# A change to a kernel

A Trainium2 kernel in raw Bass. Each change is traced through the code before it is run; then its result is given, and at the end why.

## The inputs

From the reference program:

~~~python
D_MODEL = 1024
BATCH = 1
SEQ = 512
DEPTH = 4
N_MIXERS = 3
N_A_LAYERS = (DEPTH + 2) // 3
N_B_LAYERS = (DEPTH + 1) // 3
N_C_LAYERS = DEPTH // 3
HEAD_DIM = 64
EPS = 1e-6
A_GROUPS = ((128, 1), (512, 4), (2048, 16))
A_N_GROUPS = len(A_GROUPS)
A_HEADS = 8
A_BLOCK = 128
A_IN = 3 * A_N_GROUPS * A_HEADS * HEAD_DIM
A_OUT = A_HEADS * HEAD_DIM
B_HEADS = 16
B_KV_HEADS = 4
B_IDX_HEADS = 8
B_IDX_DIM = 64
B_TOPK_MAX = 256
B_BLOCK = 128
B_SPLITS = (B_HEADS * HEAD_DIM, B_KV_HEADS * HEAD_DIM, B_KV_HEADS * HEAD_DIM,
            B_IDX_HEADS * B_IDX_DIM, B_IDX_DIM, B_IDX_HEADS)
B_IN = sum(B_SPLITS)
B_OUT = B_HEADS * HEAD_DIM
C_HEADS = 8
C_KDIM = 128
C_VDIM = 128
C_CONV = 4
C_CHUNK = 64
C_CONV_CH = 2 * C_HEADS * C_KDIM + C_HEADS * C_VDIM
C_SPLITS = (C_CONV_CH, C_HEADS * C_VDIM, C_HEADS, C_HEADS)
C_IN = sum(C_SPLITS)
C_OUT = C_HEADS * C_VDIM
D_FF = 4 * D_MODEL
NUM_BUCKETS = 32
MAX_DISTANCE = 2048
A_BIAS_COLS = A_N_GROUPS * A_HEADS
def setup_inputs(seed: int = 0) -> dict:
    key = jax.random.key(seed)
    ks = jax.random.split(key, 21)
    def nrm(k, shape, scale):
        return jax.random.normal(k, shape, jnp.float32) * scale
    def gain(k, shape):
        return 1.0 + 0.05 * jax.random.normal(k, shape, jnp.float32)
    dt = jnp.exp(jax.random.uniform(ks[20], (N_C_LAYERS, C_HEADS), jnp.float32, math.log(1e-3), math.log(1e-1)))
    return {
        'x': nrm(ks[0], (BATCH, SEQ, D_MODEL), 1.0),
        'rel_bias': nrm(ks[1], (NUM_BUCKETS, N_BIAS_COLS), 0.5),
        'norm_mix': gain(ks[2], (DEPTH, D_MODEL)),
        'norm_mlp': gain(ks[3], (DEPTH, D_MODEL)),
        'mlp_w1': nrm(ks[4], (DEPTH, D_MODEL, D_FF), D_MODEL ** -0.5),
        'mlp_w2': nrm(ks[5], (DEPTH, D_FF, D_MODEL), D_FF ** -0.5),
        'a_w_in': nrm(ks[6], (N_A_LAYERS, D_MODEL, A_IN), D_MODEL ** -0.5),
        'a_q_gain': gain(ks[7], (N_A_LAYERS, HEAD_DIM)),
        'a_k_gain': gain(ks[8], (N_A_LAYERS, HEAD_DIM)),
        'a_w_out': nrm(ks[9], (N_A_LAYERS, A_OUT, D_MODEL), A_OUT ** -0.5),
        'b_w_in': nrm(ks[10], (N_B_LAYERS, D_MODEL, B_IN), D_MODEL ** -0.5),
        'b_q_gain': gain(ks[11], (N_B_LAYERS, HEAD_DIM)),
        'b_k_gain': gain(ks[12], (N_B_LAYERS, HEAD_DIM)),
        'b_w_out': nrm(ks[13], (N_B_LAYERS, B_OUT, D_MODEL), B_OUT ** -0.5),
        'c_w_in': nrm(ks[14], (N_C_LAYERS, D_MODEL, C_IN), D_MODEL ** -0.5),
        'c_conv_w': nrm(ks[15], (N_C_LAYERS, C_CONV, C_CONV_CH), C_CONV ** -0.5),
        'c_a_log': jnp.log(jax.random.uniform(ks[16], (N_C_LAYERS, C_HEADS), jnp.float32, 1.0, 16.0)),
        'c_dt_bias': jnp.log(jnp.expm1(dt)),
        'c_o_gain': gain(ks[17], (N_C_LAYERS, C_VDIM)),
        'c_w_out': nrm(ks[18], (N_C_LAYERS, C_OUT, D_MODEL), C_OUT ** -0.5),
    }
def setup_inputs(seed=0):
    import zlib
    import numpy as np
    out = dict(_drawn_inputs(seed))
    spreads = {}
    factors = {'a_q_gain': 4.203, 'a_k_gain': 4.045, 'b_q_gain': 8.0, 'b_k_gain': 8.0, 'c_o_gain': 3.905}
    for name, (base, spread) in spreads.items():
        noise = np.random.default_rng([zlib.crc32(name.encode()), seed]).standard_normal(out[name].shape)
        drawn = base * np.exp(spread * noise) if base else spread * noise
        out[name] = __import__('jax').numpy.asarray(drawn.astype(out[name].dtype))
    for name, factor in factors.items():
        out[name] = (out[name] * factor).astype(out[name].dtype)
    return out
~~~

## The kernel

This version passes the check below. Parts that the changes do not touch are left out, as marked.

~~~python
import math
from contextlib import ExitStack
import concourse.bass as bass
import numpy as np
from concourse import mybir
F32 = mybir.dt.float32
F32R = mybir.dt.float32r
ALU = mybir.AluOpType
ACT = mybir.ActivationFunctionType
AX = mybir.AxisListType
P = 128
TOK = 512
NB = TOK // P
DM = 1024
CT = DM // P
# ... lines 16 to 20 left out
HD = 64
# ... lines 22 to 25 left out
C_HEADS = 8
BUCKETS = 32
# ... lines 28 to 30 left out
RW = TOK + P
# ... lines 32 to 42 left out
LEVELS = 7
NMASK = M_LEVEL + LEVELS
COMMON_MASKS = 4
# ... lines 46 to 64 left out
def trunk(nc, x_in, rel_bias, params, c_gates, masks, bucket_rows, bias_mask, mlp_w1, mlp_w2,
          a_w_in, a_w_out, b_w_in, b_w_out, c_w_in, c_w_out, out, layers=range(DEPTH)):
    CHUNKS = [c for c in plan() if c[1] in layers]
# ... lines 68 to 71 left out
    raw_value, at = [], [0, 0]
# ... lines 73 to 77 left out
    with ExitStack() as ctx:
        def sb(name, shape, dt=F32):
            return ctx.enter_context(nc.sbuf_tensor(name, shape, dt))
        def sem(name):
            return ctx.enter_context(nc.semaphore(name))
# ... lines 83 to 91 left out
        ident, ones, halves, causal = (com[:, k, :] for k in range(COMMON_MASKS))
# ... lines 93 to 113 left out
        bank = [ctx.enter_context(nc.psum_tensor(f"bank{k}", [P, TOK], F32)) for k in range(8)]
# ... lines 115 to 120 left out
        x_turned, x_added = sem("x_turned"), sem("x_added")
# ... lines 122 to 142 left out
        gate_exp, cols_turned, cols_copied = sem("gate_exp"), sem("cols_turned"), sem("cols_copied")
        last_spread, cmask_loaded, col_exp = sem("last_spread"), sem("cmask_loaded"), sem("col_exp")
        conv_step, conv_done, tanh_done, silu_done = sem("conv_step"), sem("conv_done"), sem("tanh_done"), sem("silu_done")
        csq_done, csum_done, cln_done, crs_done = sem("csq_done"), sem("csum_done"), sem("cln_done"), sem("crs_done")
# ... lines 147 to 152 stand in the diff
        wt_done, wt_copied = sem("wt_done"), sem("wt_copied")
        vn_done, vn_copied, ds_done, state_done = sem("vn_done"), sem("vn_copied"), sem("ds_done"), sem("state_done")
        o_done, osq_done, osum_done, oln_done, ors_done = (sem("o_done"), sem("osq_done"), sem("osum_done"),
# ... lines 156 to 158 left out
        counts = dict(s=0, t=0, v=0, y=0, tm=0)
# ... lines 160 to 196 left out
        def attention_steps(i):
            U, skew, pending = units_of(i), SKEW[KINDS[i]], None
            low = None
            for s in range(len(U) + skew):
                if s < len(U):
                    yield "scores", U[s], s
# ... lines 203 to 205 left out
                if k and k % 8 == 0:
                    low = pair_of(i, k // 8 - 1)
# ... lines 208 to 222 stand in the diff
            return [u for u in units if u["i"] == i]
# ... lines 224 to 289 left out
        gc_col, beta_col, g_last, e_last, k_decay, beta_g = (cols() for _ in range(6))
# ... lines 291 to 294 left out
        csq, ors, on = sq, em, ss
# ... lines 296 to 298 left out
        qn, kn, qe, grow, decay, qkd, at = (four() for _ in range(7))
        atl = [four() for _ in range(3)]
        Tm, Um, Wm = four(), four(), four()
        v_beta, k_beta, k_dec, wt = four(), four(), four(), four()
        vn = [part(P) for _ in range(2)]
        state = part(P)
        m_decay, m_last = cmask[:, 0, :], cmask[:, 1, :]
        m_level = [cmask[:, 2 + k, :] for k in range(LEVELS)]
        gz, ge, gu, gl_, gd, gr = (m.rearrange("p c n -> p (c n)")[0:C_HEADS, :] for m in (*atl, Tm, Um, Wm))
        def by_block(m):
# ... lines 309 to 315 stand in the diff
        def flat(m):
            return m.rearrange("p c n -> p (c n)")
        def bk4(k):
            return bank[k][:].rearrange("p (c n) -> p c n", c=NB)
        def halves_of(m, k, second):
            v = m.rearrange("p c (b z s) -> p c b z s", z=2, s=1 << k)
# ... lines 322 to 330 stand in the diff
        negmax = [small[:, 16 + k:17 + k] for k in range(4)]
# ... lines 332 to 343 left out
        def qk_of(u, g):
            rows = slice(HD * u["half"], HD * u["half"] + HD)
# ... lines 346 to 366 left out
        def _(sp):
            def load(n, k, dst, src):
                sp.dma_start(dst, src).then_inc(raw_loaded[n % 2], 16)
            def rows(w, c0, cols, kt=CT, r0=0):
# ... lines 371 to 452 left out
        def _(pool):
            def split(n, kt, value=None):
# ... lines 455 to 457 left out
                nc.gpsimd.tensor_tensor(w_lo[s][:, 0:kt, :], raw[s][:, 0:kt, :], w_hi[s][:, 0:kt, :].bitcast(F32),
                                        ALU.subtract).then_inc(w_lo_done, 1)
# ... lines 460 to 462 left out
            def qk_scale(kind, Q, dst):
                pool.wait_ge(qrs_done, Q + 1)
                nc.gpsimd.tensor_tensor(dst, dst, mem[kind]["rs"], ALU.mult).then_inc(qk_ready, 1)
            def mixer_a(i):
                n0, n1, Q = first_chunk["av", i], first_chunk["aqk", i], q_first[i]
# ... lines 468 to 482 left out
            def mixer_b(i):
                n0, Q = first_chunk["bkw", i], q_first[i]
                pool.wait_ge(copied, copy_first[i] + 1)
                pool.wait_ge(rs_done, 2 * list(layers).index(i) + 1)
                nc.gpsimd.tensor_tensor(bki, bki, rs, ALU.mult).then_inc(ki_ready, 1)
# ... lines 488 to 508 left out
            def mixer_c(i):
                n0 = first_chunk["cab", i]
                for k in range(3):
# ... lines 512 to 522 stand in the diff
                        split_ahead(n0 + 3 + 2 * h)
                        split_ahead(n0 + 4 + 2 * h)
            nc.gpsimd.memset(eps_col[:], EPS).then_inc(scaled, 1)
            nc.gpsimd.memset(eps2_col[:], EPS * EPS).then_inc(scaled, 1)
            for n in range(2):
                split(n, CHUNKS[n][3])
# ... lines 529 to 539 left out
        def _(act):
            def rounding(n, kt, raw_v=None, lin_v=None):
                s = n % 2
                raw_v = raw_value[n] if raw_v is None else raw_v
                lin_v = 2 * n - 2 if lin_v is None else lin_v
                act.wait_ge(raw_loaded[s], raw_v)
                if not isinstance(lin_v, int) or lin_v > 0:
                    act.wait_ge(lin_done, lin_v)
                nc.scalar.activation(w_hi[s][:, 0:kt, :], raw[s][:, 0:kt, :], ACT.Copy).then_inc(w_hi_done, 1)
            def round_ahead(m):
                if m + 2 < N:
                    rounding(m + 2, CHUNKS[m + 2][3])
            def prepare(m, c, x0):
                act.wait_ge(x_added, x0 + c + 1)
                gain = norm_gain(m) + c
                nc.scalar.activation(h_hi[:, c, :], x[:, c, :], ACT.Copy, scale=par[:, gain:gain + 1]).then_inc(hh_done, 1)
# ... lines 556 to 579 left out
            def hidden(j, g):
# ... lines 581 to 585 left out
                nc.scalar.activation(g_hi[:, j, :], gsq[j % 2], ACT.Copy).then_inc(gh_done, 1)
# ... lines 587 to 608 left out
            def copy_tile(t, dst, src, **kw):
                act.wait_ge(lin_done, t + 1)
                nc.scalar.activation(dst, src, ACT.Copy, **kw).then_inc(copied, 1)
            def qk_tile(kind, t, Q, dst, gain, query):
# ... lines 613 to 619 left out
                nc.scalar.activation(blocks(dst), src, ACT.Copy, scale=par[:, gain:gain + 1]).then_inc(q_evac, 1)
# ... lines 621 to 662 left out
            def mixer_a(li, i):
                n0, n1, Q, U = first_chunk["av", i], first_chunk["aqk", i], q_first[i], units_of(i)
# ... lines 665 to 691 left out
            def copy_piece(u, p):
# ... lines 693 to 698 left out
                nc.scalar.activation(mem[u["kind"]]["pt"][v % 2][:, 0:n], bank[4 + t % 2][:, 0:n],
                                     ACT.Copy).then_inc(pt_copied, 1)
            def mixer_b(li, i):
# ... lines 702 to 709 left out
                for k in range(4):
# ... lines 711 to 713 left out
                    if k == 0:
                        act.wait_ge(iw_turned, 1)
                        nc.scalar.activation(bw.rearrange("p b n -> p (b n)"), bank[4][:, 0:NB * B_IDX],
                                             ACT.Copy).then_inc(iw_ready, 1)
# ... lines 718 to 745 left out
            def y_copy_round(h):
# ... lines 747 to 749 left out
                nc.scalar.activation(by_block(byf), reversed_blocks(bank[4 + h["yt"] % 2][:]), ACT.Copy).then_inc(pt_copied, 1)
                y_round(h)
            def c_tanh(i, items):
                for h, k in items:
                    n = tanh_index(h, k)
                    if n >= 2:
                        act.wait_ge(silu_done, n - 1)
                    if k < 3:
                        act.wait_ge(conv_done, 3 * h + k + 1)
                        src = cy[h % 2][k]
                    else:
                        act.wait_ge(copied, copy_first[i] + 2 + 4 * h + 4)
                        src = cg[h % 2]
                    nc.scalar.activation(cth[n % 2], src, ACT.Tanh).then_inc(tanh_done, 1)
            def mixer_c(li, i):
                n0, n1 = first_chunk["cab", i], first_chunk["chd", i]
# ... lines 766 to 776 left out
                nc.scalar.activation(ge, ge, ACT.Exp, scale=-1.0).then_inc(gate_exp, 1)
                nc.scalar.activation(neg_a[C8, :], gate_in[C8, 0:1], ACT.Exp).then_inc(gate_exp, 1)
# ... lines 779 to 796 stand in the diff
                    for k in range(2):
                        act.wait_ge(silu_done, tanh_index(h, k) + 1)
                        nc.scalar.activation(csq[k], cy[h % 2][k], ACT.Square).then_inc(csq_done, 1)
# ... lines 800 to 803 left out
                def norms(h):
                    for k in range(2):
                        act.wait_ge(cln_done, 2 * h + k + 1)
                        nc.scalar.activation(crs[k], crs[k], ACT.Exp, scale=-0.5).then_inc(crs_done, 1)
# ... lines 808 to 813 stand in the diff
                    nc.scalar.activation(grow, bk4(2), ACT.Exp).then_inc(grow_done, 1)
                    act.wait_ge(age_done, h + 1)
                    nc.scalar.activation(decay, decay, ACT.Exp).then_inc(decay_done, 1)
                    act.wait_ge(t_turned, h + 1)
                    nc.scalar.activation(Tm, bk4(2), ACT.Copy).then_inc(t_init, 1)
                    for k in range(1, LEVELS):
                        act.wait_ge(w_done, 6 * h + k)
                        nc.scalar.activation(Wm, bk4(3), ACT.Copy).then_inc(w_copied, 1)
                        if k == 2 and nxt:
                            round_ahead(n1 + 2 * h + 2)
                    if nxt:
# ... lines 825 to 841 stand in the diff
                    act.wait_ge(osum_done, h + 1)
                    nc.scalar.activation(ors, bank[3][:], ACT.Ln, bias=eps_col[:], scale=1.0 / P).then_inc(oln_done, 1)
                    act.wait_ge(oln_done, h + 1)
                    nc.scalar.activation(ors, ors, ACT.Exp, scale=-0.5).then_inc(ors_done, 1)
                    act.wait_ge(y32_done, h + 1)
                    nc.scalar.activation(g_hi[:, h, :], on, ACT.Copy).then_inc(yh_done, 1)
                    if nxt:
                        round_ahead(n1 + 2 * h + 3)
            act.preload_act_table_set("natural_log_exp_and_others")
            act.wait_ge(const_loaded, 80)
            nc.scalar.activation(par[:, G_AQ:G_AQ + 2], par[:, G_AQ:G_AQ + 2], ACT.Copy, scale=HD ** -0.5).then_inc(scaled, 1)
            nc.scalar.activation(par[:, G_BQ:G_BQ + 1], par[:, G_BQ:G_BQ + 1], ACT.Copy, scale=HD ** -0.5).then_inc(scaled, 1)
            nc.scalar.activation(par[:, G_CONV:NPARAM], par[:, G_CONV:NPARAM], ACT.Copy, scale=0.5).then_inc(scaled, 1)
# ... lines 855 to 864 stand in the diff
                (mixer_a, mixer_b, mixer_c)[KINDS[i]](li, i)
# ... lines 866 to 869 left out
        def _(dve):
            def sum_square(m, c):
                if c == 0:
                    return
                dve.wait_ge(sq_done, 8 * m + c + 1)
                if c >= 2:
                    dve.wait_ge(ss_added, 7 * m + c - 1)
                nc.vector.tensor_tensor(ss, sq[0] if c == 1 else ss, sq[c % 2], ALU.add).then_inc(ss_added, 1)
            def low_x(m, c):
                gain = norm_gain(m) + c
                dve.wait_ge(hh_done, 8 * m + c + 1)
                nc.vector.scalar_tensor_tensor(h_lo[:, c, :], x[:, c, :], par[:, gain:gain + 1],
                                               h_hi[:, c, :].bitcast(F32), ALU.mult, ALU.subtract).then_inc(hl_done, 1)
            def residual(t0, x0, m):
                for c in range(CT):
                    dve.wait_ge(lin_done, t0 + c + 1)
                    nc.vector.tensor_tensor(x[:, c, :], x[:, c, :], lin_bank[(t0 + c) % 2][:], ALU.add).then_inc(x_added, 1)
                    if m is not None:
                        dve.wait_ge(x_added, x0 + c + 1)
                        low_x(m, c)
                        sum_square(m, c)
            def hidden(t, g):
                for j in range(8):
# ... lines 893 to 895 left out
                    nc.vector.scalar_tensor_tensor(relu_t[j % 2], lin_bank[j % 2][:], 0.0, rs, ALU.max,
                                                   ALU.mult).then_inc(relu_done, 1)
                    dve.wait_ge(gh_done, g[j + 1])
                    nc.vector.tensor_tensor(g_lo[:, j, :], gsq[j % 2], g_hi[:, j, :].bitcast(F32),
                                            ALU.subtract).then_inc(gl_done, 1)
            def mlp(li, i, m):
                T, G, X = 2 * first_chunk["mlp", i], 8 * QUARTERS * li, added(li, True)
                dve.wait_ge(rs_done, 2 * li + 2)
                with dve.Fori(0, QUARTERS - 1) as q:
# ... lines 905 to 907 left out
                    for c in range(CT):
                        dve.wait_ge(lin_done, t[8 + c + 1])
                        nc.vector.tensor_tensor(x[:, c, :], x[:, c, :], lin_bank[c % 2][:], ALU.add).then_inc(x_added, 1)
# ... lines 911 to 914 left out
            def logits(u):
# ... lines 916 to 933 left out
                dve.wait_ge(l_done, u["s0"] + len(u["pieces"]))
                nc.vector.tensor_reduce(out=negmax[k], in_=mx[k][:, 0:len(u["pieces"])], op=ALU.max, axis=AX.X,
                                        negate=True).then_inc(negmax_done, 1)
# ... lines 937 to 950 left out
            def outputs(u):
# ... lines 952 to 956 left out
                nc.vector.tensor_scalar(mem[u["kind"]]["y"][:, u["b"], HD * u["half"]:HD * u["half"] + HD],
                                        bank[6][:, 0:HD], rinv[k], None, ALU.mult).then_inc(y_done, 1)
            def y_low(h):
                dve.wait_ge(yh_done, h["y"] + 1)
                nc.vector.tensor_tensor(g_lo[:, h["f"], :], mem[h["kind"]]["yf"], g_hi[:, h["f"], :].bitcast(F32),
                                        ALU.subtract).then_inc(yl_done, 1)
# ... lines 963 to 967 left out
            def mixer_a(li, i):
                Q = q_first[i]
# ... lines 970 to 986 left out
            def mixer_b(li, i):
# ... lines 988 to 990 left out
                def index_sums(pieces):
                    for p in pieces:
                        b, hd = 3 - p // 8, p % 8
                        n = P * (b + 1)
                        dve.wait_ge(idx_relu, p + 1)
                        w = bw[:, b, hd:hd + 1]
                        if hd == 0:
                            nc.vector.tensor_scalar(score[b], brelu[p % 2][:, 0:n], w, None, ALU.mult).then_inc(idx_acc, 1)
                        else:
                            dve.wait_ge(idx_acc, p)
                            nc.vector.scalar_tensor_tensor(score[b], brelu[p % 2][:, 0:n], w, score[b], ALU.mult,
                                                           ALU.add).then_inc(idx_acc, 1)
                def top(b, rounds):
                    if 0 in rounds:
                        dve.wait_ge(idx_acc, 8 * (4 - b))
                        nc.vector.tensor_tensor(score[b][:, P * b:P * b + P], score[b][:, P * b:P * b + P], causal,
                                                ALU.add).then_inc(topk_step, 1)
                        step[0] += 1
                    for _ in rounds:
                        dve.wait_ge(topk_step, step[0])
                        nc.vector.max(best, score[b]).then_inc(topk_step, 1)
                        dve.wait_ge(topk_step, step[0] + 1)
                        nc.vector.match_replace(out=score[b], in_to_replace=best, in_values=score[b],
                                                imm_value=TAKEN).then_inc(topk_step, 1)
                        step[0] += 2
                    if ROUNDS - 1 in rounds:
# ... lines 1017 to 1031 stand in the diff
                    elif what == "weigh" and p == u["tp"] - 1:
                        outputs(u)
                    elif what == "low":
                        y_low(u)
            def c_copy(i, h, k):
                dve.wait_ge(lin_done, 2 * first_chunk["chd", i] + 4 * h + k + 1)
                b = lin_bank[k % 2][:]
                if k < 3:
                    t = 3 * h + k
                    if t >= 2:
                        dve.wait_ge(conv_done, t - 1)
                    nc.vector.tensor_tensor(cx[t % 2], b, rs, ALU.mult).then_inc(copied, 1)
                else:
                    nc.vector.scalar_tensor_tensor(cg[h % 2], b, 0.5, rs, ALU.mult, ALU.mult).then_inc(copied, 1)
            def conv_steps(i, h, k, steps):
                t = 3 * h + k
                y, xt = cy[h % 2][k], cx[t % 2]
                for s in steps:
                    w = par[:, G_CONV + (3 - s) * 3 * C_HEADS + k * C_HEADS + h:][:, 0:1]
                    if s == 0:
                        dve.wait_ge(copied, copy_first[i] + 2 + 4 * h + k + 1)
                        nc.vector.tensor_scalar(y, xt, w, None, ALU.mult).then_inc(conv_step, 1)
                    else:
                        dve.wait_ge(conv_step, 3 * t + s)
                        nc.vector.scalar_tensor_tensor(y[:, s:], xt[:, :TOK - s], w, y[:, s:], ALU.mult,
                                                       ALU.add).then_inc(conv_step if s < 3 else conv_done, 1)
            def silu(h, k):
                n = tanh_index(h, k)
                dve.wait_ge(tanh_done, n + 1)
                y = cy[h % 2][k] if k < 3 else cg[h % 2]
                nc.vector.scalar_tensor_tensor(y, cth[n % 2], 1.0, y, ALU.add, ALU.mult).then_inc(silu_done, 1)
            def c_gates_steps(i):
# ... lines 1064 to 1070 left out
                nc.vector.tensor_tensor(beta_row[C8, :], lin_bank[0][C8, :], rs[C8, :], ALU.mult).then_inc(copied, 1)
                dve.wait_ge(lin_done, 2 * first_chunk["cab", i] + 2)
                nc.vector.tensor_tensor(gz, lin_bank[1][C8, :], rs[C8, :], ALU.mult).then_inc(copied, 1)
# ... lines 1074 to 1081 stand in the diff
                dve.wait_ge(gate_exp, 4)
                nc.vector.tensor_scalar(gu, ge, 1.0, None, ALU.add).then_inc(gate_ln, 1)
                dve.wait_ge(gate_ln, 1)
# ... lines 1085 to 1090 stand in the diff
                link(nc.vector.scalar_tensor_tensor(gd, gd, 0.0, ge, ALU.is_equal, ALU.mult))
                link(nc.vector.tensor_tensor(gr, gr, gd, ALU.add))
                link(nc.vector.scalar_tensor_tensor(gr, gz, 0.0, gr, ALU.max, ALU.add))
                link(nc.vector.tensor_scalar(gr, gr, neg_a[C8, :], -1.0, ALU.mult, ALU.mult))
                for c in range(NB):
                    ins = nc.vector.tensor_tensor_scan(gc_row[C8, P * c:P * c + P], ones[C8, :], gr[:, P * c:P * c + P],
                                                       0.0, ALU.mult, ALU.add)
                ins.then_inc(gates_ready, 1)
# ... lines 1099 to 1111 stand in the diff
                dve.wait_ge(col_exp, 2)
                nc.vector.tensor_tensor(k_decay, bank[4][:, 0:32].rearrange("p (c h) -> p c h", c=NB), gc_col,
                                        ALU.subtract).then_inc(col_exp, 1)
                def normed(h):
                    dve.wait_ge(crs_done, 2 * h + 2)
                    nc.vector.scalar_tensor_tensor(flat(qn), cy[h % 2][0], float(P) ** -0.5, crs[0], ALU.mult, ALU.mult)
                    nc.vector.tensor_tensor(flat(kn), cy[h % 2][1], crs[1], ALU.mult).then_inc(qkn_done, 1)
                def keys_scaled(h):
                    dve.wait_ge(kv_turned, h + 1)
                    nc.vector.tensor_tensor(v_beta, bk4(5), spread(beta_col, h), ALU.mult)
                    nc.vector.tensor_tensor(k_beta, bk4(4), spread(beta_g, h), ALU.mult)
                    if h == 0:
                        dve.wait_ge(col_exp, 4)
# ... lines 1125 to 1131 stand in the diff
                for h in range(C_HEADS):
                    nxt = h + 1 < C_HEADS
                    dve.wait_ge(grow_done, h + 1)
                    for c in range(NB):
                        ins = nc.vector.scalar_tensor_tensor(decay[:, c, :], bk4(2)[:, c, :], gc_col[:, c, h:h + 1],
                                                             m_decay, ALU.subtract, ALU.add)
                    ins.then_inc(age_done, 1)
                    dve.wait_ge(qkn_done, h + 1)
                    nc.vector.tensor_tensor(qe, qn, grow, ALU.mult).then_inc(qe_done, 1)
                    dve.wait_ge(kk_done, h + 1)
                    dve.wait_ge(decay_done, h + 1)
# ... lines 1143 to 1152 stand in the diff
                            a = halves_of(Tm, k, False)
                            nc.vector.tensor_tensor(a, a, packed(6, k), ALU.subtract).then_inc(t_done, 1)
                        a = halves_of(Um, k, True)
                        nc.vector.tensor_tensor(a, a, packed(7, k), ALU.subtract).then_inc(u_done, 1)
                        for tile, steps in beside[k] if nxt else ():
                            if steps is None:
# ... lines 1159 to 1172 stand in the diff
                                                           ALU.add).then_inc(state_done, 1)
                    if nxt:
                        normed(h + 1)
                    dve.wait_ge(ors_done, h + 1)
                    nc.vector.scalar_tensor_tensor(on, bank[2][:], par[:, G_CO:G_CO + 1], ors, ALU.mult,
                                                   ALU.mult).then_inc(on_done, 1)
                    dve.wait_ge(on_done, h + 1)
                    dve.wait_ge(silu_done, tanh_index(h, 3) + 1)
                    nc.vector.tensor_tensor(on, on, cg[h % 2], ALU.mult).then_inc(y32_done, 1)
# ... lines 1182 to 1184 left out
                    nc.vector.tensor_tensor(g_lo[:, h, :], on, g_hi[:, h, :].bitcast(F32), ALU.subtract).then_inc(yl_done, 1)
                    if nxt:
                        c_copy(i, h + 1, 3)
# ... lines 1188 to 1191 left out
                                    bmask_sb[0:BIAS_COLS, TOK:RW], ALU.add).then_inc(bias_added, 1)
# ... lines 1193 to 1201 stand in the diff
                mlp(li, i, 2 * li + 2 if li + 1 < len(layers) else None)
# ... lines 1203 to 1208 left out
        def _(pe):
            def product(n, t, acts, kt, lo, hi, act_sem, act0, tok):
# ... lines 1211 to 1225 left out
                lo, hi = lo * len(steps) // 24, hi * len(steps) // 24
# ... lines 1227 to 1230 left out
                for k in range(lo, hi):
                    o, lhsT, rhs, c, start, stop = steps[k]
                    if act_sem is not None and (k == 0 or steps[k - 1][3] < c) :
# ... lines 1234 to 1251 left out
            def out_proj(li, i):
                n0 = first_chunk["out", i]
                kt = CHUNKS[n0][3]
                for k in range(4):
                    for j in range(2):
                        lo = 24 * (kt - 1) // kt if k == 0 else 0
                        product(n0 + k, 2 * (n0 + k) + j, (g_hi, g_lo), kt, lo, 24, yl_done, y_first[i], None)
            def mlp_quarter(n, v_h, v_lo, v_x, v_relu, v_g):
                for k in range(8):
                    s = (n + k) % 2
                    for j in range(2):
# ... lines 1263 to 1265 left out
                        if t < 2:
                            pe.wait_ge(x_added, v_x[t - 1])
                        elif t < 10:
                            pe.wait_ge(relu_done, v_relu[t - 1])
                        else:
                            pe.wait_ge(x_added, v_x[t - 9])
# ... lines 1272 to 1334 left out
            def attention(i, fill):
                step, part, parts = 0, 0, 1
                for what, u, s in attention_steps(i):
                    if what == "scores":
                        step, part = s, 0
                        U = units_of(i)
# ... lines 1341 to 1352 left out
            def mixer_a(li, i):
                n0, n1, Q = first_chunk["av", i], first_chunk["aqk", i], q_first[i]
# ... lines 1355 to 1359 left out
                def tile(n, k, lo, hi):
                    product(n + k // 2, 2 * n + k, H, CT, lo, hi, None, 0, None)
                for k in range(6):
                    tile(n1, k, 0, 12)
                    if k:
# ... lines 1365 to 1370 stand in the diff
                    if s >= 8 * A_PAIRS:
                        return
                    if f + 1 == A_PAIRS:
                        if part == 0 and k >= 2:
                            out_ahead(i, (k - 2) // 3, 6 * ((k - 2) % 3), 6 * ((k - 2) % 3) + 6)
                        return
# ... lines 1377 to 1383 stand in the diff
                n0, Q = first_chunk["bkw", i], q_first[i]
                t0 = 2 * n0
                product(n0, t0, H, CT, 0, 24, hl_done, 16 * li, None)
                norm(2 * li, True)
                product(n0, t0 + 1, H, CT, 0, 24, None, 0, None)
                for k in range(4):
                    product(n0 + 1 + k // 2, t0 + 2 + k, H, CT, 0, 24, None, 0, None)
# ... lines 1391 to 1415 left out
                def fill(s, part, parts):
                    k = s - 8 * (B_HEADS // 2 - 1)
                    if part == 0 and 0 <= k < 8:
                        out_ahead(i, k // 4, 6 * (k % 4), min(6 * (k % 4) + 6, 21))
                attention(i, fill)
            def mixer_c(li, i):
                n0, n1 = first_chunk["cab", i], first_chunk["chd", i]
# ... lines 1423 to 1426 left out
                def fill(h, lo, hi):
                    if h == C_HEADS:
                        for j in range(2):
                            a, z = (min(max(v - 48 * j, 0), 48) * 21 // 48 for v in (lo, hi))
                            if a < z:
                                out_ahead(i, j, a, z)
                    else:
                        for k in range(4):
# ... lines 1435 to 1451 stand in the diff
                        if k == 1:
                            pe.wait_ge(wt_copied, h) if h else pe.wait_ge(col_exp, 3)
                        nc.tensor.matmul(bank[3 + k][:], ones, csq[k], start=True, stop=True).then_inc(csum_done, 1)
                def key_products(h):
                    pe.wait_ge(qkn_done, h + 1)
                    for c in range(NB):
                        nc.tensor.matmul(bk4(6)[:, c, :], kn[:, c, :], kn[:, c, :], start=True, stop=True)
# ... lines 1459 to 1471 left out
                for h in range(C_HEADS):
# ... lines 1473 to 1482 left out
                    pe.wait_ge(u_done, 7 * h + 1)
                    for c in range(NB):
                        mm = nc.tensor.transpose(bk4(2)[:, c, :], Um[:, c, :], ident)
                    mm.then_inc(t_turned, 1)
                    filler(FILL["t"])
                    for k in range(1, LEVELS):
                        if k == 1:
# ... lines 1490 to 1496 stand in the diff
                        filler(FILL_W[k])
                        pe.wait_ge(w_copied, 6 * h + k)
                        pe.wait_ge(u_done, 7 * h + k)
                        for c in range(NB):
                            if k < LEVELS - 1:
                                nc.tensor.matmul(packed(6, k)[:, c], Um[:, c, :], halves_of(Wm, k, False)[:, c],
                                                 start=True, stop=True)
                        for c in range(NB):
                            mm = nc.tensor.matmul(packed(7, k)[:, c], Wm[:, c, :], halves_of(Um, k, True)[:, c],
                                                  start=True, stop=True)
                        mm.then_inc(tw_done, 1)
                        filler(FILL_TW[k])
                    pe.wait_ge(u_done, 7 * h + 7)
# ... lines 1510 to 1514 left out
                    for c in range(NB):
                        mm = nc.tensor.matmul(bk4(5)[:, c, :], Um[:, c, :], v_beta[:, c, :], start=True, stop=c == 0)
                        if c:
# ... lines 1518 to 1520 left out
                            mm = nc.tensor.matmul(bk4(5)[:, c, :], wt[:, c, :], state, start=False, stop=True)
                        mm.then_inc(vn_done, 1)
# ... lines 1523 to 1529 stand in the diff
                        if c == NB - 1:
                            mm.then_inc(o_done, 1)
                        else:
# ... lines 1533 to 1542 stand in the diff
            pe.wait_ge(const_loaded, 80)
            for k, (a, z) in enumerate(((0, TOK), (TOK, RW))):
# ... lines 1545 to 1548 left out
            for c in range(CT):
                if c >= 2:
                    pe.wait_ge(x_added, c - 1)
# ... lines 1552 to 1559 left out
            pe.wait_ge(x_added, added(len(layers), False))
# ... lines 1561 to 1575 left out
def constants():
# ... lines 1577 to 1588 left out
    rows = np.zeros((BUCKETS, RW), np.float32)
    rows[t5_bucket(np.maximum(dist, 0)), np.arange(RW)] = dist >= 0
# ... lines 1591 to 1626 left out
~~~

## The check

Each version is built for the chip and then run in the instruction-level simulator with its race detector on. The run must end, and the outputs must be finite and agree with the reference within bounds. A version can fail by a data race, a semaphore race, a deadlock, NaN or inf, wrong values, a read of memory that it has not written, or a refusal by the build. The simulator fills memory that was never written with NaN and refuses most reads of bytes that still belong to an earlier tile.

## Change 1, to the kernel above

~~~diff
--- before.py
+++ after.py
@@ -147,6 +147,7 @@
         qkn_done, rows_spread, age_done = sem("qkn_done"), sem("rows_spread"), sem("age_done")
         decay_done, grow_done, qe_done = sem("decay_done"), sem("grow_done"), sem("qe_done")
         kk_done, kv_turned, kv_scaled = sem("kk_done"), sem("kv_turned"), sem("kv_scaled")
+        level0_done = sem("level0_done")
         at_raw, at_done, atl_done = sem("at_raw"), sem("at_done"), sem("atl_done")
         u_done, t_turned, t_init, t_done = sem("u_done"), sem("t_turned"), sem("t_init"), sem("t_done")
         w_done, w_copied, tw_done = sem("w_done"), sem("w_copied"), sem("tw_done")
@@ -208,15 +209,15 @@
                     yield "outputs", low, s
                 for p in range(U[k]["tp"]):
                     yield "turn", U[k], p
-                    if low is not None:
-                        yield "low", low, s
-                        low = None
                     if pending is not None:
                         yield ("weigh", *pending)
                     pending = U[k], p
                 if k % 8 == 7:
                     yield ("weigh", *pending)
                     pending = None
+                if low is not None:
+                    yield "low", low, s
+                    low = None
             yield "outputs", pair_of(i, U[-1]["f"]), s
             yield "low", pair_of(i, U[-1]["f"]), s
         def units_of(i):
@@ -309,7 +310,7 @@
             return m.rearrange("p (b n) -> p b n", b=NB)
         def reversed_blocks(m):
             return by_block(m)[:, :, ::-1]
-        INDEX_PIECES = {k: range(4 * z, 4 * z + 4) for z, k in enumerate((0, 1, 6, 7, 10, 11))}
+        INDEX_PIECES = {k: range(4 * z, 4 * z + 4) for z, k in enumerate((0, 1, 3, 4, 7, 8))}
         ROUNDS = TOPK // 8
         def norm_gain(m):
             return (G_MIX if m % 2 == 0 else G_MLP) + CT * layers[m // 2]
@@ -322,9 +323,9 @@
             return v[:, :, :, 1 if second else 0, :]
         def packed(bank_k, k):
             return bank[bank_k][:, 0:NB * 64].rearrange("p (c b s) -> p c b s", c=NB, s=1 << k)
-        FILL = dict(rows=40, t=44, wt=83, vn=(85, 87, 89, 91), ds=(86, 88, 90, 92), osum=96)
-        FILL_W = {k: 44 + 6 * k - 3 for k in range(1, LEVELS)}
-        FILL_TW = {k: 44 + 6 * k for k in range(1, LEVELS)}
+        FILL = dict(rows=34, t=38, wt=82, vn=(83, 85, 87, 89), ds=(84, 86, 88, 91), osum=96)
+        FILL_W = {k: 38 + 7 * k - 4 for k in range(1, LEVELS)}
+        FILL_TW = {k: 38 + 7 * k for k in range(1, LEVELS)}
         mem = {0: dict(y=ay, l=al, pt=apt, sq=asq, rs=ars, yf=ayf, bias=abias),
                1: dict(y=by, l=bl, pt=bpt, sq=bsq, rs=brs, yf=byf, bias=bbias)}
         mx = [small[:, 4 * k:4 * k + 3] for k in range(4)]
@@ -512,11 +513,9 @@
                     split_ahead(n0 + k)
                 for h in range(C_HEADS):
                     pool.wait_ge(at_done, h + 1)
-                    for k in range(LEVELS):
-                        if k >= 3:
+                    for k in range(1, LEVELS):
+                        if k > 3:
                             pool.wait_ge(w_done, 6 * h + k - 3)
-                        if k == 3:
-                            pool.wait_ge(u_done, 7 * h + 1)
                         nc.gpsimd.tensor_tensor(atl[k % 3], at, m_level[k].unsqueeze(1).to_broadcast([P, NB, P]),
                                                 ALU.mult).then_inc(atl_done, 1)
                     if h + 1 < C_HEADS:
@@ -779,18 +778,17 @@
                 act.wait_ge(gate_ln, 1)
                 nc.scalar.activation(gl_, gu, ACT.Ln).then_inc(gate_exp, 1)
                 round_ahead(n1)
-                round_ahead(n1 + 1)
-                c_tanh(i, [(0, 0), (0, 1), (0, 2)])
                 act.wait_ge(cols_turned, 1)
-                nc.scalar.activation(gc_col.rearrange("p c h -> p (c h)"), bank[2][:, 0:32], ACT.Copy).then_inc(cols_copied, 1)
-                nc.scalar.activation(beta_col.rearrange("p c h -> p (c h)"), bank[3][:, 0:32], ACT.Copy).then_inc(cols_copied, 1)
-                act.preload_act_table_set("natural_log_exp_and_others")
+                nc.scalar.activation(flat(gc_col), bank[2][:, 0:32], ACT.Copy).then_inc(cols_copied, 1)
+                nc.scalar.activation(flat(beta_col), bank[3][:, 0:32], ACT.Copy).then_inc(cols_copied, 1)
                 act.wait_ge(cols_copied, 2)
                 nc.scalar.activation(beta_g, gc_col, ACT.Exp).then_inc(col_exp, 1)
                 act.wait_ge(last_spread, 1)
-                nc.scalar.activation(e_last.rearrange("p c h -> p (c h)"), bank[4][:, 0:32], ACT.Exp).then_inc(col_exp, 1)
+                nc.scalar.activation(flat(e_last), bank[4][:, 0:32], ACT.Exp).then_inc(col_exp, 1)
+                c_tanh(i, [(0, 0), (0, 1), (0, 2)])
                 act.wait_ge(col_exp, 3)
                 nc.scalar.activation(k_decay, k_decay, ACT.Exp).then_inc(col_exp, 1)
+                act.preload_act_table_set("natural_log_exp_and_others")
                 def squares(h):
                     if h >= 2:
                         act.wait_ge(osum_done, h - 1)
@@ -808,6 +806,7 @@
                 squares(0)
                 logs(0)
                 norms(0)
+                round_ahead(n1 + 1)
                 for h in range(C_HEADS):
                     nxt = h + 1 < C_HEADS
                     act.wait_ge(rows_spread, h + 1)
@@ -825,17 +824,18 @@
                         c_tanh(i, [(h + 1, 0), (h + 1, 1)])
                     act.wait_ge(wt_done, h + 1)
                     nc.scalar.activation(wt, bk4(4), ACT.Copy, scale=-1.0).then_inc(wt_copied, 1)
-                    c_tanh(i, ([(h + 1, 2)] if nxt else []) + [(h, 3)])
                     for c in range(NB):
                         act.wait_ge(vn_done, 4 * h + c + 1)
                         nc.scalar.activation(vn[c % 2], bk4(5)[:, c, :], ACT.Copy).then_inc(vn_copied, 1)
                         if c == 0:
+                            c_tanh(i, ([(h + 1, 2)] if nxt else []) + [(h, 3)])
+                        if c == 1:
                             if nxt:
                                 squares(h + 1)
                             act.preload_act_table_set("natural_log_exp_and_others")
-                        if c == 1 and nxt:
+                        if c == 2 and nxt:
                             logs(h + 1)
-                        if c == 2 and nxt:
+                        if c == 3 and nxt:
                             norms(h + 1)
                     act.wait_ge(o_done, h + 1)
                     nc.scalar.activation(csq[0], bank[2][:], ACT.Square).then_inc(osq_done, 1)
@@ -855,10 +855,10 @@
             act.wait_ge(scaled, 5)
             act.wait_ge(bias_added, 1)
             nc.scalar.dma_start(bias_dram, bias_rows[0:BIAS_COLS, :]).then_inc(bias_saved, 16)
-            for n in range(2):
-                rounding(n, CHUNKS[n][3])
             for c in range(CT):
                 prepare(0, c, 0)
+                if c in (3, 7):
+                    rounding(c // 4, CHUNKS[c // 4][3])
             act.wait_ge(bias_saved, 16)
             for li, i in enumerate(layers):
                 norm(2 * li, KINDS[i])
@@ -1017,15 +1017,19 @@
                         dve.wait_ge(topk_step, step[0])
                         nc.vector.tensor_scalar(score[b], score[b], TAKEN / 1.5, MASKED, ALU.is_gt,
                                                 ALU.mult).then_inc(mask_ready, 1)
-                rounds = {2: (3, range(0, 4)), 3: (3, range(4, 8)), 4: (3, range(8, 12)), 5: (3, range(12, 16)),
-                          8: (2, range(0, 7)), 9: (2, range(7, 14)), 10: (2, range(14, 16))}
+                beside = {2: ((3, 0, 4),), 3: ((3, 4, 8),), 4: ((3, 8, 12),), 5: ((3, 12, 16),), 6: ((2, 0, 5),),
+                          7: ((2, 5, 9),), 8: ((2, 9, 14),), 9: ((2, 14, 16), (1, 0, 4)), 10: ((1, 4, 9),),
+                          11: ((1, 9, 16),)}
                 for k in range(12):
-                    if k in rounds:
-                        top(*rounds[k])
-                    index_sums(INDEX_PIECES.get(k, ()))
+                    rounds = [(b, r) for b, lo, hi in beside.get(k, ()) for r in range(lo, hi)]
+                    pieces = list(INDEX_PIECES.get(k, ()))
+                    for z in range(max(len(rounds), len(pieces))):
+                        if z < len(rounds):
+                            top(rounds[z][0], rounds[z][1:])
+                        if z < len(pieces):
+                            index_sums(pieces[z:z + 1])
                     if k >= 2:
                         add_eps(1, Q + k - 2, k < 10)
-                top(1, range(ROUNDS))
                 for what, u, p in attention_steps(i):
                     if what == "scores":
                         logits(u)
@@ -1074,8 +1078,6 @@
                 dve.wait_ge(copied, copy_first[i] + 2)
                 dve.wait_ge(cmask_loaded, 32)
                 nc.vector.tensor_scalar(gz, gz, gate_in[C8, 1:2], None, ALU.add).then_inc(gate_z, 1)
-                c_copy(i, 0, 0)
-                c_copy(i, 0, 1)
                 dve.wait_ge(gate_exp, 1)
                 link(nc.vector.tensor_scalar(beta_row[C8, :], beta_row[C8, :], 1.0, 0.5, ALU.add, ALU.mult))
                 nc.vector.tensor_copy(head_sel[C8], ident[C8, 0:C_HEADS].unsqueeze(2).to_broadcast([C_HEADS, C_HEADS, P]))
@@ -1085,6 +1087,7 @@
                 link(nc.vector.tensor_scalar(gd, gu, 1.0, None, ALU.subtract))
                 link(nc.vector.tensor_scalar(gr, gd, 1e-30, None, ALU.max))
                 link(nc.vector.reciprocal(gr, gr))
+                c_copy(i, 0, 0)
                 link(nc.vector.tensor_tensor(gr, gr, ge, ALU.mult))
                 dve.wait_ge(gate_exp, 5)
                 link(nc.vector.tensor_tensor(gr, gr, gl_, ALU.mult))
@@ -1099,13 +1102,15 @@
             def mixer_c(li, i):
                 dve.wait_ge(rs_done, 2 * li + 1)
                 c_gates_steps(i)
-                conv_steps(i, 0, 0, range(4))
+                c_copy(i, 0, 1)
+                for k in (0, 1):
+                    conv_steps(i, 0, k, range(4))
+                silu(0, 0)
                 c_copy(i, 0, 2)
+                conv_steps(i, 0, 2, range(4))
+                silu(0, 1)
                 c_copy(i, 0, 3)
-                for k in (1, 2):
-                    conv_steps(i, 0, k, range(4))
-                for k in range(3):
-                    silu(0, k)
+                silu(0, 2)
                 dve.wait_ge(col_exp, 1)
                 nc.vector.tensor_tensor(beta_g, beta_g, beta_col, ALU.mult)
                 dve.wait_ge(last_spread, 1)
@@ -1125,7 +1130,7 @@
                     nc.vector.tensor_tensor(k_dec, bk4(4), spread(k_decay, h), ALU.mult).then_inc(kv_scaled, 1)
                 def spread(col, h):
                     return col[:, :, h:h + 1].to_broadcast([P, NB, P])
-                beside = {1: ((0, None), (0, (0, 1))), 2: ((0, (2, 3)), (1, None)), 3: ((1, (0, 1)),), 4: ((1, (2, 3)),),
+                beside = {1: ((0, (0, 1, 2)),), 2: ((1, None), (0, (3,))), 3: ((1, (0, 1)),), 4: ((1, (2, 3)),),
                           5: ((2, None), (2, (0,))), 6: ((2, (1, 2, 3)),)}
                 normed(0)
                 keys_scaled(0)
@@ -1143,10 +1148,15 @@
                     nc.vector.tensor_tensor(at, bk4(6), decay, ALU.mult).then_inc(at_raw, 1)
                     dve.wait_ge(at_raw, h + 1)
                     nc.vector.tensor_tensor(at, at, bk4(3), ALU.mult).then_inc(at_done, 1)
+                    dve.wait_ge(at_done, h + 1)
+                    nc.vector.tensor_tensor(Um, at, m_level[0].unsqueeze(1).to_broadcast([P, NB, P]),
+                                            ALU.mult).then_inc(level0_done, 1)
+                    dve.wait_ge(level0_done, h + 1)
+                    nc.vector.tensor_tensor(Um, ident.unsqueeze(1).to_broadcast([P, NB, P]), Um,
+                                            ALU.subtract).then_inc(u_done, 1)
                     nc.vector.tensor_tensor(qkd, bk4(7), decay, ALU.mult)
-                    dve.wait_ge(atl_done, 7 * h + 1)
-                    nc.vector.tensor_tensor(Um, ident.unsqueeze(1).to_broadcast([P, NB, P]), atl[0],
-                                            ALU.subtract).then_inc(u_done, 1)
+                    if nxt:
+                        c_copy(i, h + 1, 0)
                     for k in range(1, LEVELS):
                         dve.wait_ge(tw_done, 6 * h + k)
                         if k < LEVELS - 1:
@@ -1159,14 +1169,16 @@
                                 c_copy(i, h + 1, tile)
                             else:
                                 conv_steps(i, h + 1, tile, steps)
-                    for k in range(3):
-                        if nxt:
-                            silu(h + 1, k)
+                    if nxt:
+                        silu(h + 1, 0)
+                        silu(h + 1, 1)
                     for c in range(NB - 1):
                         dve.wait_ge(ds_done, 3 * h + c + 1)
                         src = bank[6 + c % 2][:, 0:P]
                         if c == 0:
                             nc.vector.tensor_copy(state, src).then_inc(state_done, 1)
+                            if nxt:
+                                silu(h + 1, 2)
                             silu(h, 3)
                         else:
                             nc.vector.scalar_tensor_tensor(state, state, e_last[:, c, h:h + 1], src, ALU.mult,
@@ -1193,9 +1205,13 @@
             for c in range(CT):
                 dve.wait_ge(x_turned, c + 1)
                 nc.vector.tensor_copy(x[:, c, :], bank[4 + c % 2][:]).then_inc(x_added, 1)
-                dve.wait_ge(x_added, c + 1)
-                low_x(0, c)
-                sum_square(0, c)
+                if c:
+                    dve.wait_ge(x_added, c)
+                    low_x(0, c - 1)
+                    sum_square(0, c - 1)
+            dve.wait_ge(x_added, CT)
+            low_x(0, CT - 1)
+            sum_square(0, CT - 1)
             for li, i in enumerate(layers):
                 (mixer_a, mixer_b, mixer_c)[KINDS[i]](li, i)
                 residual(2 * first_chunk["out", i], added(li, False), 2 * li + 1)
@@ -1365,6 +1381,7 @@
                         sum_qk(0, Q + k - 1)
                     tile(n1, k, 12, 24)
                 sum_qk(0, Q + 5)
+                tile(n1 + 3, 0, 0, 24)
                 pe.wait_ge(copied, copy_first[i] + 12)
                 def fill(s, part, parts):
                     f, k = s // 8, s % 8
@@ -1377,7 +1394,7 @@
                     Q1, n2 = Q + 6 * (f + 1), n1 + 3 * (f + 1)
                     if part == min(1, parts - 1) and 1 <= k <= 6:
                         sum_qk(0, Q1 + k - 1)
-                    if k < 6:
+                    if k < 6 and s:
                         tile(n2, k, 24 * part // parts, 24 * (part + 1) // parts)
                 attention(i, fill)
             def mixer_b(li, i):
@@ -1435,17 +1452,19 @@
                             a, z = max(lo, 24 * k), min(hi, 24 * k + 24)
                             if a < z:
                                 product(n1 + 2 * h + k // 2, 2 * n1 + 4 * h + k, H, CT, a - 24 * k, z - 24 * k, None, 0, None)
-                fill(0, 0, 96)
+                fill(0, 0, 60)
                 pe.wait_ge(gates_ready, 1)
                 for k, rows in enumerate((gc_row, beta_row)):
                     for c in range(NB):
                         mm = nc.tensor.transpose(bank[2 + k][:, C_HEADS * c:C_HEADS * c + C_HEADS],
                                                  rows[C8, P * c:P * c + P], ident[C8, C8])
                 mm.then_inc(cols_turned, 1)
+                fill(0, 60, 84)
                 pe.wait_ge(cols_copied, 2)
                 pe.wait_ge(cmask_loaded, 32)
                 nc.tensor.matmul(bank[4][:, 0:32], m_last, gc_col.rearrange("p c h -> p (c h)"), start=True,
                                  stop=True).then_inc(last_spread, 1)
+                fill(0, 84, 96)
                 def norm_sums(h):
                     for k in range(2):
                         pe.wait_ge(csq_done, 2 * h + k + 1)
@@ -1490,7 +1509,7 @@
                             pe.wait_ge(t_init, h + 1)
                         else:
                             pe.wait_ge(t_done, 5 * h + k - 1)
-                        pe.wait_ge(atl_done, 7 * h + k + 1)
+                        pe.wait_ge(atl_done, 6 * h + k)
                         for c in range(NB):
                             mm = nc.tensor.matmul(bk4(3)[:, c, :], atl[k % 3][:, c, :], Tm[:, c, :], start=True, stop=True)
                         mm.then_inc(w_done, 1)
@@ -1523,7 +1542,7 @@
                         if c:
                             nc.tensor.matmul(bk4(2)[:, c, :], state, qe[:, c, :], start=True, stop=False)
                         filler(FILL["vn"][c])
-                        if c == 1 and h + 1 < C_HEADS:
+                        if c == 2 and h + 1 < C_HEADS:
                             norm_sums(h + 1)
                         pe.wait_ge(vn_copied, 4 * h + c + 1)
                         mm = nc.tensor.matmul(bk4(2)[:, c, :], vn[c % 2], qkd[:, c, :], start=c == 0, stop=True)
@@ -1533,10 +1552,10 @@
                             nc.tensor.matmul(bank[6 + c % 2][:, 0:P], k_dec[:, c, :], vn[c % 2], start=True,
                                              stop=True).then_inc(ds_done, 1)
                         filler(FILL["ds"][c])
+                    pe.wait_ge(osq_done, h + 1)
+                    nc.tensor.matmul(bank[3][:], ones, csq[0], start=True, stop=True).then_inc(osum_done, 1)
                     if h + 1 < C_HEADS:
                         key_products(h + 1)
-                    pe.wait_ge(osq_done, h + 1)
-                    nc.tensor.matmul(bank[3][:], ones, csq[0], start=True, stop=True).then_inc(osum_done, 1)
                     filler(FILL["osum"])
                     if h + 1 < C_HEADS:
                         turn_keys(h + 1)
~~~

### Trace

1. Hunks in order.
- New semaphore `level0_done`.
- `attention_steps`: the "low" step moves to the end of its trip.
- `INDEX_PIECES` keys change.
- `FILL`, `FILL_W`, `FILL_TW` change how far PE filler runs.
- Pool: `atl` is made for levels 1..6 only, with fewer waits; `atl_done` counts 6 per head.
- ACT `mixer_c`: order of tanh, column copies, exps and round-aheads; squares, logs and norms one chunk later.
- ACT start: weight rounding moves among the `prepare` calls.
- DVE `mixer_b`: top-k rounds interleaved with index sums.
- DVE `mixer_c`: `c_copy`, `conv_steps`, `silu` reordered; `Um` (level 0) made on DVE; `qkd` moves after the `u_done` increment; `c_copy(h+1, 0)` moves ahead of the level loop.
- DVE start: `low_x` lags one tile.
- PE: `mixer_a` tile `n1 + 3` moved early; `mixer_c` prefix fill split in three; `atl_done` value; `norm_sums` at c == 2; `osum` before `key_products`.

2. `atl` slots. Levels 1..6 use slots 1,2,0,1,2,0. Level 4 waits `w_done` 6h+1, the reader of slot 1; level 6 waits 6h+3, the reader of slot 0. Levels 1..3 of head h+1 overwrite slots read in head h by levels 4..6. The line `pool.wait_ge(at_done, h + 1)` covers them, because DVE waits for `tw_done` 6h+6 before the next head, and PE issues that product after the level-6 read. PE now waits `atl_done` 6h+k: level 1 of head 0 waits 1, level 6 of head 7 waits 48. Counts agree.

3. Level 0 on DVE. `Um = at * m_level[0]` waits `at_done` h+1, and the subtraction waits `level0_done` h+1, so both same-engine read-after-writes are fenced. `m_level[0]` is in `cmask`, waited for by `dve.wait_ge(cmask_loaded, 32)`. All operands are SBUF. Earlier users of `Um` are PE's transposes and products of the previous head and DVE's own level updates; DVE has since passed `ds_done` of that head, which PE raises after its wait for that head's last `u_done` and after those products for chunk 0, and `ors_done`, which follows the last one. No overwrite hazard.

4. What did the old place of `qkd` protect? Before, DVE ran `qkd = bk4(7) * decay`, then the subtraction with `u_done`. Now the order is subtraction with `.then_inc(u_done, 1)` (value 7h+1), then `nc.vector.tensor_tensor(qkd, bk4(7), decay, ALU.mult)`, which carries no increment. Two things depended on it: readers of `qkd`, and the next writer of bank 7.
   - Readers: PE reads `qkd` in the output product after `pe.wait_ge(u_done, 7 * h + 7)`, raised by later DVE instructions, so the data has been written by then.
   - Writer: in the level loop PE does `nc.tensor.matmul(packed(7, k)[:, c], ...)`, with `packed(7, k)` being `bank[7][:, 0:256]`. At k=1 this overwrites half of bank 7, on all 128 partitions, the same columns `qkd` reads.

5. Is PE's k=1 write ordered after the `qkd` read by any other chain? For head 0, PE runs `wait u_done 1`, transposes `Um` to bank 2, `t_turned`, `filler(38)`, `wait t_init 1`, `wait atl_done 1`, products to bank 3, `w_done`, `filler(41)`, `wait w_copied 1`, `wait u_done 1`, then products into banks 6 and 7.
   - `u_done` 1 is raised before `qkd` starts.
   - `t_init` comes from ACT after `t_turned`; of ACT's waits before it, `age_done` refers to earlier DVE work and `rows_spread` to earlier PE work.
   - `atl_done` 1 comes from Pool after `at_done` 1, also before `qkd`.
   - `w_copied` 1 comes from ACT after `w_done` 1.
   None of these needs anything DVE does after `u_done` 1.

6. Could the filler supply the order? After `qkd` DVE runs `c_copy(i, 1, 0)`, which raises `copied`. The lines in `product` that wait before a lin bank is reused are left out. Tile 2 of the next head is the one that reuses `lin_bank[0]`, and by `fill` it begins at unit 48. Before the k=1 write, filler reaches `FILL_W[1]` = 38+7-4 = 41, inside tile 1 (24..48). Tile 1 reuses `lin_bank[1]`, whose last copy was `c_copy(0, 3)`, long before. So bank reuse gives no edge here. For a middle head such as h=3 the numbers are the same: `u_done` 22, `w_copied` 19, filler 41. At h=7 there is no `c_copy` at all between `qkd` and the loop, and the filler is `out_ahead`. The level-2 write is ordered, since u_done 7h+2 follows `qkd` on the DVE queue; only level 1 is exposed.

7. Consequence. DVE's read of bank 7 and PE's write to bank 7 are on independent engines with no semaphore between. The Trainium skill's PSUM page says that a TensorE write and a VectorE access to one bank and quadrant at once raise `PSUM_COLLISION`, and that PSUM must be guarded by bank × quadrant with semaphores. In time, `qkd` (512 fp32 columns) will probably finish during the transposes and two ACT copies, so values would likely be right; an ordering check still sees an unordered pair. Bank 6 does not share this: its reader `at` is finished before `u_done` 7h+1.

8. Earlier code, in case something fails first. Start: DVE copies tile c, then does `low_x(0, c-1)`; PE needs only `x_added` c-1, raised before that, so `prepare` and the sums advance. Rounding after c=3 and c=7 waits only for loads, both slots being fresh.

9. `mixer_b`. Block 3 needs `idx_acc` 8, supplied by k=0,1; block 2 starts at k=6 needing 16, supplied by k=3,4; block 1 starts at k=9 needing 24, supplied by k=7,8. `top(b, (r,))` runs r=0..15 once per block, and `step[0]` advances as before. The index order on PE and ACT follows the same table in lines left out.

10. Attention: "low" stays in the same trip for all engines, as they share the generator. `mixer_a`: tile `n1 + 3` is done in full up front and `if k < 6 and s` drops its only repeat, s=0. Whether that chunk's ACT rounding is issued in time sits in left-out lines.

11. `mixer_c` prefix. PE fill to 60 needs `c_copy(0,0)`, which DVE does before `gates_ready`; fill to 84 needs `c_copy(0,1)`, done directly after the gates; tile 2 completes at 72 before `cols_copied` is waited on, so `c_copy(0,2)` is met. ACT copies the columns before its tanh, so no cycle. In the head tail, `norm_sums` at c=2 matches squares at c=1, and logs at c=2 come after that vn copy, so PE and ACT both advance. `c_copy(h+1,1)` at level 2 finds unit 48 filled by `FILL_W[2]`.

12. Weighing. The bank 7 pair in `mixer_c` is unordered on every schedule and every head, from h=0. The only open doubt before it is the rounding order in `mixer_a`, unseen. The forecast is a data race on PSUM bank 7 between DVE's `qkd` read and PE's level-1 `packed(7, 1)` write.

Verdict before the run: it fails with a data race (chance of passing: 7 in 100).

### Result

The version failed with a data race.

~~~text
PsumBankConflict: PSUM bank conflict (core 0): PE WRITE(bank7) and the earlier DVE READ(bank7) both use PSUM bank 7, partitions 0-31, and nothing orders them: the earlier instruction is DVE instruction #1196 and engine PE is only synchronized with DVE instructions through #1195.
Prior Instruction I-6867 : DVE TensorTensor out=[dt.float32@arena_set+13123:[[20840, 128], [1, 512]]] in=[dt.float32@bank7_set:[[512, 128], [1, 512]], dt.float32@arena_set+12611:[[20840, 128], [1, 512]]] op=AluOpType.mult 
Current Instruction I-14153 :  PE Matmult out=[dt.float32@bank7_set:[[512, 128], [1, 64]]] in=[dt.float32@arena_set+16197:[[20840, 128], [4, 32], [1, 2]], dt.float32@arena_set+16707:[[20840, 128], [1, 128]]] start_tensor_calc=True stop_tensor_calc=True tile_size=(128, 128) tile_position=(0, 0) 
~~~

## Trying a fix

Steps 4 to 6 of the trace found this. DVE #1196, the multiply of `bank7` into `qkd`, follows the subtraction that raises `u_done` to 7h+1, at #1195. The PE Matmult write is the level-1 `packed(7, k)`. The read must come before that increment.

~~~diff
--- before.py
+++ after.py
@@ -1152,8 +1152,8 @@
                     nc.vector.tensor_tensor(Um, at, m_level[0].unsqueeze(1).to_broadcast([P, NB, P]),
                                             ALU.mult).then_inc(level0_done, 1)
+                    nc.vector.tensor_tensor(qkd, bk4(7), decay, ALU.mult)
                     dve.wait_ge(level0_done, h + 1)
                     nc.vector.tensor_tensor(Um, ident.unsqueeze(1).to_broadcast([P, NB, P]), Um,
                                             ALU.subtract).then_inc(u_done, 1)
-                    nc.vector.tensor_tensor(qkd, bk4(7), decay, ALU.mult)
                     if nxt:
                         c_copy(i, h + 1, 0)
~~~

With `qkd` ahead of the subtraction, the wait of PE for `u_done` 7h+1 also covers the bank 7 read, as before the change. Level 0 stays on DVE and no count moves. `qkd` uses neither `Um` nor `at`, so no new dependency arises. The remaining risk is a later fault in the tail of `mixer_c` or in left-out waits, hidden until now; the printed orders there look sound. Chance of passing: 84 in 100.

The patched version passed the check.

The pass confirms that placing `qkd` before the subtraction closes the reported conflict and that no later fault was hidden; the patched version was not run on a chip. The patch cures the fault: the `u_done` wait that PE already has now covers the read. It gives up the overlap of that read with PE's transposes of `Um`. Level 0 on DVE stays. The slot between the `level0_done` wait and the subtraction would serve as well. The sentence "The read must come before that increment" is too strict: an increment on the `qkd` multiply, with a PE wait for it before the level-1 write to bank 7, would order the pair too.

## Why change 1 failed

The rule that decides the case is the one on the Trainium skill's PSUM page: guard PSUM by bank × quadrant, since a TensorE write that meets a VectorE access raises `PSUM_COLLISION`.

Before the change, `qkd` stood ahead of the subtraction that makes `Um`, so PE's `u_done` wait covered the read as well.

The hazard is real on a chip. Whether the two overlap in time there is not run; two ACT copies and PE work lie between.

The trace in hindsight. The forecast was right. Steps 4 and 5 decided it. Recounted, the values hold: `FILL_W[1]` 41, `FILL_W[2]` 48, `u_done` 22 and `w_copied` 19 at h=3, `atl_done` 48 at the last level.

Step 5 counts `rows_spread` as PE work, but its incrementing line is left out, so that is a guess. Step 6 rests on left-out waits in `product`, step 9 on the unseen PE and ACT side of the index pieces, and step 10 on unseen rounding. Step 12 is wrong to call the rounding in `mixer_a` the only open doubt, since step 9 had left another.

The patched version's pass settles, for the simulator, the doubts in steps 9 and 10. Step 7's "probably finish" is not run.

To carry over. When a PSUM read that has no increment is moved behind the increment of its neighbour on the same engine, check which waits relied on that neighbour to cover the read, and find the next access by another engine to that bank and quadrant.
